# A change to a kernel

A Trainium2 kernel in Tile. Each change is traced through the code before it is run; then its result is given, and at the end why.

## The inputs

From the reference program:

~~~python
D_MODEL = 1024
BATCH = 1
SEQ = 1024
DEPTH = 1
N_MIXERS = 3
EPS = 1e-6
ATTN_GROUPS = ((128, 1), (512, 4), (2048, 16))
ATTN_N_GROUPS = len(ATTN_GROUPS)
ATTN_HEADS_PER_GROUP = 8
ATTN_HEAD_DIM = 64
ATTN_BLOCK = 128
ATTN_GROUP_WIDTH = ATTN_HEADS_PER_GROUP * ATTN_HEAD_DIM
ATTN_IN_WIDTH = ATTN_N_GROUPS * 3 * ATTN_GROUP_WIDTH
CONV_CHANNELS = D_MODEL
CONV_WIDTH = 31
HGRN_EXPAND = 128
HGRN_HEADS = D_MODEL // HGRN_EXPAND
HGRN_KEY_DIM = HGRN_HEADS * HGRN_EXPAND
HGRN_HEAD_V = D_MODEL // HGRN_HEADS
HGRN_VALUE_DIM = HGRN_HEADS * HGRN_HEAD_V
HGRN_CHUNK = 64
FFN_HIDDEN = 2816
FFN_CONV_WIDTH = 3
N_ATTN_LAYERS = len(range(0, DEPTH, N_MIXERS))
N_CONV_LAYERS = len(range(1, DEPTH, N_MIXERS))
N_HGRN_LAYERS = len(range(2, DEPTH, N_MIXERS))
kernel_name = "hybrid_dilated_attn_conformer_hgrn2_trunk"
_drawn_inputs = setup_inputs
def setup_inputs(seed: int = 0) -> dict:
    key = jax.random.key(seed)
    ks = iter(jax.random.split(key, 32))
    D = D_MODEL
    F2 = 2 * FFN_HIDDEN
    def nrm(shape, scale):
        return scale * jax.random.normal(next(ks), shape, jnp.float32)
    def gain(shape):
        return 1.0 + nrm(shape, 0.02)
    return {
        "x": nrm((BATCH, SEQ, D), 1.0),
        "mixer_norm": gain((DEPTH, D)),
        "ffn_norm": gain((DEPTH, D)),
        "attn_w_in": nrm((N_ATTN_LAYERS, D, ATTN_IN_WIDTH), D ** -0.5),
        "attn_q_gain": gain((N_ATTN_LAYERS, ATTN_N_GROUPS, ATTN_HEAD_DIM)),
        "attn_k_gain": gain((N_ATTN_LAYERS, ATTN_N_GROUPS, ATTN_HEAD_DIM)),
        "attn_w_out": nrm((N_ATTN_LAYERS, ATTN_GROUP_WIDTH, D), ATTN_GROUP_WIDTH ** -0.5),
        "conv_w_in": nrm((N_CONV_LAYERS, D, 2 * CONV_CHANNELS), D ** -0.5),
        "conv_b_in": nrm((N_CONV_LAYERS, 2 * CONV_CHANNELS), 0.02),
        "conv_dw_w": nrm((N_CONV_LAYERS, CONV_WIDTH, CONV_CHANNELS), CONV_WIDTH ** -0.5),
        "conv_dw_b": nrm((N_CONV_LAYERS, CONV_CHANNELS), 0.02),
        "conv_ln_g": gain((N_CONV_LAYERS, CONV_CHANNELS)),
        "conv_ln_b": nrm((N_CONV_LAYERS, CONV_CHANNELS), 0.02),
        "conv_w_out": nrm((N_CONV_LAYERS, CONV_CHANNELS, D), CONV_CHANNELS ** -0.5),
        "conv_b_out": nrm((N_CONV_LAYERS, D), 0.02),
        "hgrn_w_in": nrm((N_HGRN_LAYERS, D, 2 * HGRN_KEY_DIM + 2 * HGRN_VALUE_DIM), D ** -0.5),
        "hgrn_lb_logits": nrm((DEPTH, HGRN_KEY_DIM), 1.0),
        "hgrn_norm_g": gain((N_HGRN_LAYERS, HGRN_VALUE_DIM)),
        "hgrn_w_out": nrm((N_HGRN_LAYERS, HGRN_VALUE_DIM, D), HGRN_VALUE_DIM ** -0.5),
        "ffn_w_up": nrm((DEPTH, D, F2), D ** -0.5),
        "ffn_conv_w": nrm((DEPTH, FFN_CONV_WIDTH, F2), FFN_CONV_WIDTH ** -0.5),
        "ffn_conv_b": nrm((DEPTH, F2), 0.02),
        "ffn_w_down": nrm((DEPTH, FFN_HIDDEN, D), FFN_HIDDEN ** -0.5),
    }
def setup_inputs(seed=0):
    import zlib
    import numpy as np
    out = dict(_drawn_inputs(seed))
    spreads = {}
    factors = {'mixer_norm': 8.0,
     'ffn_norm': 3.78,
     'attn_q_gain': 8.0,
     'attn_k_gain': 8.0,
     'ffn_conv_b': 3.773}
    for name, (base, spread) in spreads.items():
        noise = np.random.default_rng([zlib.crc32(name.encode()), seed]).standard_normal(out[name].shape)
        drawn = base * np.exp(spread * noise) if base else spread * noise
        out[name] = __import__('jax').numpy.asarray(drawn.astype(out[name].dtype))
    for name, factor in factors.items():
        out[name] = (out[name] * factor).astype(out[name].dtype)
    return out
~~~

## The kernel

This version passes the check below.

~~~python
from contextlib import ExitStack
import concourse.bass as bass
import concourse.tile as tile
from concourse import mybir
from concourse.masks import make_identity
from concourse._compat import with_exitstack
F32 = mybir.dt.float32
F32R = mybir.dt.float32r
I32 = mybir.dt.int32
AF = mybir.ActivationFunctionType
ALU = mybir.AluOpType
AX = mybir.AxisListType
PSUM = bass.MemoryType.PSUM
DRAM = bass.MemoryType.DRAM
P = 128
S = 1024
D = 1024
KT = D // P
NH = 8
DH = 64
GW = NH * DH
DIL = (1, 4, 16)
F = 2816
NF = F // P
EPS = 1e-6
NEG = -1e30
WA = 12
WB = 12
LA = 2
T0 = 4
T = [-.55, 1.1, 1.2, 2.7, 3.05, 5.05, 6.5, 7.5, 7.6, 8.5, 9.5, 8.6]
@with_exitstack
def trunk(ctx: ExitStack, tc: tile.TileContext, x, mixer_norm, ffn_norm, w_in, q_gain, k_gain,
          w_out, w_up, conv_w, conv_b, w_down, out):
    nc = tc.nc
    const = ctx.enter_context(tc.tile_pool(name="const", bufs=1))
    hh = const.tile([P, KT, S], F32R, name="hh")
    hl = const.tile([P, KT, S], F32R, name="hl")
    ident = const.tile([P, P], F32, name="ident")
    make_identity(nc, ident)
    gbc = const.tile([P, D], F32, name="gbc")
    half = const.tile([P, 8], F32, name="half")
    nc.gpsimd.memset(half, -0.5)
    mask = const.tile([P, 2, P], F32, name="mask")
    nc.gpsimd.memset(mask, 0.0)
    nc.gpsimd.affine_select(out=mask[:, 0], in_=mask[:, 0], compare_op=ALU.is_ge, fill=NEG, base=0,
                            pattern=[[1, P]], channel_multiplier=-1)
    nc.gpsimd.affine_select(out=mask[:, 1], in_=mask[:, 1], compare_op=ALU.is_ge, fill=NEG, base=0,
                            pattern=[[-1, P]], channel_multiplier=1)
    mask2 = const.tile([P, P], F32, name="mask2")
    par = const.tile([P, P], I32, name="par")
    nc.gpsimd.iota(par, pattern=[[1, P]], base=0, channel_multiplier=1)
    nc.vector.tensor_scalar(par, par, 1, None, op0=ALU.bitwise_and)
    nc.vector.tensor_scalar(mask2, par, NEG, None, op0=ALU.mult)
    nc.gpsimd.affine_select(out=mask2, in_=mask2, compare_op=ALU.is_ge, fill=NEG, base=0,
                            pattern=[[-1, P]], channel_multiplier=1)
    gains = const.tile([P, 6], F32, name="gains")
    cw = const.tile([P, 4, 2 * NF], F32, name="cw")
    grow = const.tile([6, P], F32, name="grow")
    dram = ctx.enter_context(tc.tile_pool(name="dram", bufs=1, space=DRAM))
    ud = {(g, hf): dram.tile([S, 264], F32, name=f"ud{g}{hf}") for g in range(3) for hf in range(2)}
    od = dram.tile([S, GW], F32, name="od")
    small = ctx.enter_context(tc.tile_pool(name="small", bufs=4))
    def rstd(ss, n, count):
        t = small.tile([P, 8], F32, name="ms")
        r = small.tile([P, 8], F32, name="rs")
        nc.gpsimd.tensor_scalar(t[:, :n], ss, 1.0 / count, EPS, op0=ALU.mult, op1=ALU.add)
        nc.gpsimd.tensor_tensor(r[:, :n], t[:, :n], half[:, :n], op=ALU.pow)
        return r[:, :n]
    pw = tc.tile_pool(name="pw", bufs=1, side="left", reuse_waits="tile")
    AW = pw.__enter__()
    pa = tc.tile_pool(name="pa", bufs=1, side="right", reuse_waits="tile")
    A = pa.__enter__()
    ppa = tc.tile_pool(name="ppa", bufs=1, space=PSUM, reuse_waits="tile")
    PA = ppa.__enter__()
    class Normed:
        def __init__(self, i, xt):
            self.i, self.xt = i, xt
            self.n = A.tile([P, D], F32, name="xn", tag="sm", bufs=2)
            ss = small.tile([P, 1], F32, name="ss1")
            nc.scalar.activation(self.n, xt, AF.Square, accum_out=ss)
            self.r = rstd(ss, 1, D)
        def scale(self):
            nc.vector.scalar_tensor_tensor(self.n, self.xt, self.r, gbc, op0=ALU.mult, op1=ALU.mult)
        def turn(self, q):
            pt = PA.tile([P, 4, P], F32, name="xT", tag="s", bufs=2)
            for j in range(4):
                kt = 4 * q + j
                nc.tensor.transpose(pt[:, j], self.n[:, kt * P:(kt + 1) * P], ident)
            dst = (slice(None), slice(4 * q, 4 * q + 4), slice(self.i * P, (self.i + 1) * P))
            nc.scalar.copy(hh[dst], pt)
            nc.vector.tensor_sub(hl[dst], pt, hh[dst].bitcast(F32))
    def toks(g, t, c):
        if g == 0:
            return t[..., c * P:(c + 1) * P]
        if g == 1:
            r, b = divmod(c, 2)
            return t[..., b * 512 + r:(b + 1) * 512:4]
        return t[..., c::8]
    def rows(g, t, c):
        if g == 0:
            return t[c * P:(c + 1) * P, :]
        if g == 1:
            r, b = divmod(c, 2)
            return t[b * 512:(b + 1) * 512, :].rearrange("(n r) c -> r n c", r=4)[r]
        return t.rearrange("(n r) c -> r n c", r=8)[c]
    units = [(0, 0), (1, 0), (2, 0), (1, 1), (2, 1), (0, 1)]
    last = {2: 0, 5: 1}
    Ws = {}
    def load_x(i):
        xt = A.tile([P, D], F32, name="xt", tag="wraw", bufs=2)
        nc.sync.dma_start(xt, x[i * P:(i + 1) * P, :])
        return xt
    def load_w(u, kt):
        g, hf = units[u]
        raw = AW.tile([P, 3, 256], F32, name="raw", bufs=3)
        src = w_in[kt * P:(kt + 1) * P, g * 3 * GW:(g + 1) * 3 * GW]
        nc.sync.dma_start(raw, src.rearrange("p (t c) -> p t c", t=3)[:, :, hf * 256:(hf + 1) * 256])
        w = AW.tile([P, 2, 768], F32R, name="w", bufs=WA)
        rv = raw.rearrange("p t c -> p (t c)")
        nc.scalar.copy(w[:, 0], rv)
        (nc.vector if kt % 2 else nc.gpsimd).tensor_sub(w[:, 1], rv, w[:, 0].bitcast(F32))
        Ws[u, kt] = w
    class Block:
        def __init__(self, u, n):
            self.u = u
            self.g, self.hf = units[u]
            self.c = n
            self.has_prev = n > 0 if self.g == 0 else self.g == 1 and n % 2 == 1
            self.prev = None
            self.pT = {}
        def project(self, k):
            if k == 0:
                self.qk = PA.tile([P, 512], F32, name="qk", bufs=2)
            if k == 2:
                self.vp = PA.tile([P, 256], F32, name="vp", bufs=1)
            if k < KT:
                a, b = toks(self.g, hh[:, k], self.c), toks(self.g, hl[:, k], self.c)
                w = Ws[self.u, k]
                nc.tensor.matmul(self.qk, a, w[:, 0, :512], start=k == 0, stop=False)
                nc.tensor.matmul(self.qk, a, w[:, 1, :512], start=False, stop=False)
                nc.tensor.matmul(self.qk, b, w[:, 0, :512], start=False, stop=k == KT - 1)
            k -= 2
            if k >= 0:
                a, b = toks(self.g, hh[:, k], self.c), toks(self.g, hl[:, k], self.c)
                w = Ws[self.u, k]
                nc.tensor.matmul(self.vp, a, w[:, 0, 512:], start=k == 0, stop=False)
                nc.tensor.matmul(self.vp, a, w[:, 1, 512:], start=False, stop=False)
                nc.tensor.matmul(self.vp, b, w[:, 0, 512:], start=False, stop=k == KT - 1)
        def norm(self):
            sq = A.tile([P, 512], F32, name="sq", bufs=1)
            nc.scalar.activation(sq, self.qk, AF.Square)
            ss = small.tile([P, 8], F32, name="ss8")
            nc.vector.tensor_reduce(ss, sq.rearrange("p (h d) -> p h d", d=DH), axis=AX.X, op=ALU.add)
            self.r = rstd(ss, 8, DH)
        def scale(self):
            self.qn = A.tile([P, 8, DH], F32, name="qn", bufs=2)
            nc.vector.tensor_tensor(self.qn, self.qk.rearrange("p (h d) -> p h d", d=DH),
                                    self.r[:, :, None].to_broadcast([P, 8, DH]), op=ALU.mult)
        def values(self):
            self.v = v = A.tile([P, 4, 2, DH], F32R, name="v", bufs=4)
            vv = self.vp.rearrange("p (h d) -> p h d", h=4)
            nc.scalar.copy(v[:, :, 0], vv)
            nc.vector.tensor_sub(v[:, :, 1], vv, v[:, :, 0].bitcast(F32))
        def kept(self):
            self.kT = kT = A.tile([P, 2, 2, 2 * P], F32R, name="kT", bufs=3)
            if self.has_prev:
                for z in range(2):
                    nc.gpsimd.tensor_copy(kT[:, z, :, :P], self.prev.kT[:, z, :, P:])
        def heads_T(self):
            g = self.g
            tr = PA.tile([P, 4, P], F32, name="tr", tag="tr", bufs=2)
            for j in range(4):
                nc.tensor.transpose(tr[:, j], self.qn[:, 2 * j:2 * j + 2], ident)
            self.qT = qT = A.tile([P, 2, 2, P], F32R, name="qT", bufs=2)
            kT = self.kT
            gq, gk = gains[:, g:g + 1], gains[:, 3 + g:4 + g]
            nc.scalar.activation(qT[:, 0], tr[:, 0:2], AF.Copy, scale=gq)
            nc.vector.scalar_tensor_tensor(qT[:, 1], tr[:, 0:2], gq, qT[:, 0].bitcast(F32),
                                           op0=ALU.mult, op1=ALU.subtract)
            kc = kT[:, :, :, P:]
            nc.scalar.activation(kc[:, 0], tr[:, 2:4], AF.Copy, scale=gk)
            nc.vector.scalar_tensor_tensor(kc[:, 1], tr[:, 2:4], gk, kc[:, 0].bitcast(F32),
                                           op0=ALU.mult, op1=ALU.subtract)
        def scores(self):
            g, hf, c = self.g, self.hf, self.c
            self.lo = lo = 0 if self.has_prev else P
            self.nk = 2 if self.has_prev else 1
            sc = [PA.tile([P, 2, 2 * P], F32, name=f"s{e}", tag="s", bufs=2) for e in range(2)]
            for p in range(2):
                for n, (zq, zk) in enumerate(((0, 0), (0, 1), (1, 0))):
                    for e in range(2):
                        hd = slice(e * DH, (e + 1) * DH)
                        nc.tensor.matmul(sc[e][:, p, lo:], self.qT[hd, zq, p], self.kT[hd, zk, p, lo:],
                                         start=n == 0, stop=n == 2)
            if self.u not in last:
                st = A.tile([P, 264], F32, name="ust", bufs=3)
            else:
                self.mt = A.tile([P, 3, 264], F32, name="mt", bufs=2)
                for z, gg in enumerate([gg for gg in range(3) if gg != g]):
                    nc.sync.dma_start(self.mt[:, z], rows(g, ud[gg, hf], c))
                st = self.mt[:, 2]
            self.st = st
            self.sm = sm = A.tile([P, 4, 2 * P], F32, name="sm", tag="sm", bufs=2)
            m = mask.rearrange("p a b -> p (a b)")[:, lo:] if g < 2 else mask2
            for h in range(4):
                p, e = divmod(h, 2)
                nc.vector.tensor_tensor_reduce(
                    out=sm[:, h, lo:], in0=sc[e][:, p, lo:], in1=m, op0=ALU.add, op1=ALU.min,
                    scale=-1.0, scalar=3e38, accum_out=st[:, 256 + h:257 + h])
                nc.scalar.activation(sm[:, h, lo:], sm[:, h, lo:], AF.Exp, scale=-1.0,
                                     bias=st[:, 256 + h:257 + h], accum_out=st[:, 260 + h:261 + h])
        def weights_T(self, p):
            lo, nk = self.lo, self.nk
            pt = PA.tile([P, 2, nk, P], F32, name="pt", tag="tr", bufs=2)
            for e in range(2):
                for j in range(nk):
                    nc.tensor.transpose(pt[:, e, j], self.sm[:, 2 * p + e, lo + j * P:lo + (j + 1) * P],
                                        ident)
            self.pT[p] = pT = A.tile([P, 2, 2, nk, P], F32R, name="pT", tag="pt", bufs=2)
            nc.scalar.copy(pT[:, 0], pt)
            nc.vector.tensor_sub(pT[:, 1], pt, pT[:, 0].bitcast(F32))
        def attend(self, p):
            g, hf, c = self.g, self.hf, self.c
            nk, pT, st = self.nk, self.pT[p], self.st
            vs = (self.prev.v, self.v) if self.has_prev else (self.v,)
            if p == 0:
                self.uo = PA.tile([P, 4, 2, DH], F32, name="u", bufs=1)
            uo = self.uo
            for e in range(2):
                h = 2 * p + e
                for j in range(nk):
                    nc.tensor.matmul(uo[:, h], pT[:, 0, e, j], vs[j][:, h],
                                     start=j == 0, stop=False)
                    nc.tensor.matmul(uo[:, h, 0], pT[:, 1, e, j], vs[j][:, h, 0],
                                     start=False, stop=j == nk - 1)
            if p == 0:
                return
            nc.vector.tensor_reduce(st[:, 0:256].rearrange("p (h d) -> p h d", h=4),
                                    uo.rearrange("p h z d -> p h d z"), axis=AX.X, op=ALU.add)
            if self.u in last:
                self.merge()
            else:
                nc.sync.dma_start(rows(g, ud[g, hf], c), st)
        def merge_weights(self):
            if self.u not in last:
                return
            mt = self.mt
            nm = small.tile([P, 4], F32, name="nm")
            neg, sums = mt[:, :, 256:260], mt[:, :, 260:264]
            nc.vector.tensor_reduce(nm, neg.rearrange("p g h -> p h g"), axis=AX.X, op=ALU.min)
            e = small.tile([P, 3, 4], F32, name="e")
            nc.vector.tensor_tensor(e, nm[:, None, :].to_broadcast([P, 3, 4]), neg, op=ALU.subtract)
            nc.scalar.activation(e, e, AF.Exp)
            z3 = small.tile([P, 3, 4], F32, name="z3")
            nc.gpsimd.tensor_tensor(z3, e, sums, op=ALU.mult)
            z = small.tile([P, 4], F32, name="z")
            nc.gpsimd.tensor_add(z, z3[:, 0], z3[:, 1])
            nc.gpsimd.tensor_add(z, z, z3[:, 2])
            self.e, self.z = e, z
        def merge_others(self):
            if self.u not in last:
                return
            mt = self.mt
            rz = small.tile([P, 4], F32, name="rz")
            nc.vector.reciprocal(rz, self.z)
            self.f = f = small.tile([P, 3, 4], F32, name="f")
            nc.gpsimd.tensor_tensor(f, self.e, rz[:, None, :].to_broadcast([P, 3, 4]), op=ALU.mult)
            self.o3 = o3 = A.tile([P, 2, 4, DH], F32, name="o3", bufs=1)
            for gg in range(2):
                nc.gpsimd.tensor_tensor(o3[:, gg], mt[:, gg, 0:256].rearrange("p (h d) -> p h d", h=4),
                                        f[:, gg, :, None].to_broadcast([P, 4, DH]), op=ALU.mult)
            nc.gpsimd.tensor_add(o3[:, 0], o3[:, 0], o3[:, 1])
        def merge(self):
            hf = self.hf
            o = A.tile([P, 4, DH], F32, name="o", bufs=2)
            nc.vector.tensor_tensor(o, self.st[:, 0:256].rearrange("p (h d) -> p h d", h=4),
                                    self.f[:, 2, :, None].to_broadcast([P, 4, DH]), op=ALU.mult)
            nc.gpsimd.tensor_add(o, o, self.o3[:, 0])
            self.o = o.rearrange("p h d -> p (h d)")
            if self is not blocks[-1]:
                nc.sync.dma_start(rows(self.g, od, self.c)[:, hf * 256:(hf + 1) * 256], self.o)
    plan = []
    def at(t, f, *args):
        plan.append((t, len(plan), f, args))
    xs = {}
    def get_x(i):
        xs[i] = load_x(i)
        if i == 0:
            nc.sync.dma_start(gbc, mixer_norm.to_broadcast([P, D]))
    def first(i):
        xs[i] = Normed(i, xs[i])
    def tp_gains():
        for t in range(2):
            nc.sync.dma_start(grow[0:3, t * DH:(t + 1) * DH], q_gain)
            nc.sync.dma_start(grow[3:6, t * DH:(t + 1) * DH], k_gain)
        tp = PA.tile([P, 512], F32, name="tp", tag="tr", bufs=2)
        nc.tensor.transpose(tp[:, :6], grow, ident[:6, :6])
        nc.vector.tensor_scalar(gains[:, 0:3], tp[:, 0:3], DH ** -0.5, None, op0=ALU.mult)
        nc.vector.tensor_copy(gains[:, 3:6], tp[:, 3:6])
    blocks = [Block(u, n) for u in range(6) for n in range(8)]
    for i in range(8):
        at(8 * i - 12 if i else -20, get_x, i)
        at(8 * i - 8.5 if i > 1 else -19 + 15.45 * i, first, i)
        at(8 * i - 5.5 if i else -18, lambda i: xs[i].scale(), i)
        at(8 * i - 3.5 if i else -17, lambda i: xs[i].turn(0), i)
        at(8 * i - 3.4 if i else -16.9, lambda i: xs[i].turn(1), i)
    at(2.5, tp_gains)
    SP = WA - KT
    for u in range(6):
        for kt in range(KT):
            if u == 0:
                at(-4 + kt * 0.1, load_w, u, kt)
            elif kt < SP:
                at(64 * u - 32 + 4 * kt, load_w, u, kt)
            else:
                at(64 * u - KT + (kt - SP) + 2 + .9, load_w, u, kt)
    for i, b in enumerate(blocks):
        b.prev = blocks[i - 1] if b.has_prev else None
        for k in range(KT + 2):
            at(8 * i + k, b.project, k)
        e = 8 * i + 8
        at(e + T[0], b.norm)
        at(e + T[1], b.values)
        at(e + T[2], b.kept)
        at(e + T[3], b.scale)
        at(e + T[4], b.heads_T)
        at(e + T[5], b.scores)
        at(e + T[6], b.weights_T, 0)
        at(e + T[7], b.weights_T, 1)
        at(e + T[8], b.merge_weights)
        at(e + T[9], b.attend, 0)
        at(e + T[10], b.attend, 1)
        at(e + T[11], b.merge_others)
    Bs = {}
    wo = {}
    N = 8 * len(blocks)
    def load_wo(kt):
        wo[kt] = A.tile([P, D], F32, name="wraw", tag="wraw", bufs=2)
        nc.sync.dma_start(wo[kt], w_out[kt * P:(kt + 1) * P, :])
    def second_phase():
        nonlocal pw
        pw.__exit__(None, None, None)
        pw = tc.tile_pool(name="pb", bufs=1, side="left", reuse_waits="tile")
        Bs["B"] = B = pw.__enter__()
        Bs["x1"] = [None] * 8
        nc.sync.dma_start(gbc, ffn_norm.to_broadcast([P, D]))
    def split_wo(kt):
        wo[kt] = split(wo[kt], nc.vector if kt % 2 else nc.gpsimd)
        if kt < 2:
            load_wo(kt + 2)
    def split(raw, eng):
        B = Bs["B"]
        h = B.tile(list(raw.shape), F32R, name="wh", tag="w", bufs=WB)
        l = B.tile(list(raw.shape), F32R, name="wl", tag="w", bufs=WB)
        nc.scalar.copy(h, raw)
        eng.tensor_sub(l, raw, h.bitcast(F32))
        return h, l
    def load_x1(i):
        Bs["x1"][i] = Bs["B"].tile([P, D], F32, name=f"x1_{i}", tag="x1", bufs=8)
        tc.keep_in_program_order(nc.sync.dma_start(Bs["x1"][i], x[i * P:(i + 1) * P, :]))
    ols, oTs, ys, n2 = {}, {}, {}, {}
    def load_o(i):
        ol = A.tile([P, GW], F32, name="ol", tag="qn", bufs=2)
        w = GW if i < 7 else 256
        nc.sync.dma_start(ol[:, :w], od[i * P:(i + 1) * P, :w])
        ols[i] = ol
    def turn_o(i):
        tr = PA.tile([P, 4, P], F32, name="otr", tag="tr", bufs=2)
        for j in range(4):
            src = blocks[-1].o[:, (j - 2) * P:(j - 1) * P] if i == 7 and j > 1 else ols[i][:, j * P:(j + 1) * P]
            nc.tensor.transpose(tr[:, j], src, ident)
        oTs[i] = oT = A.tile([P, 2, 4, P], F32R, name="oT", tag="pt", bufs=2)
        nc.scalar.copy(oT[:, 0], tr)
        nc.vector.tensor_sub(oT[:, 1], tr, oT[:, 0].bitcast(F32))
    def out_project(i, hf):
        y = PA.tile([P, 512], F32, name="y", tag="qk", bufs=2)
        oT = oTs[i]
        cs = slice(hf * 512, (hf + 1) * 512)
        for kt in range(4):
            wh, wl = wo[kt]
            nc.tensor.matmul(y, oT[:, 0, kt], wh[:, cs], start=kt == 0, stop=False)
            nc.tensor.matmul(y, oT[:, 0, kt], wl[:, cs], start=False, stop=False)
            nc.tensor.matmul(y, oT[:, 1, kt], wh[:, cs], start=False, stop=kt == 3)
        x1 = Bs["x1"][i]
        nc.vector.tensor_add(x1[:, cs], x1[:, cs], y)
    at(N - 12, load_wo, 0)
    at(N - 11.9, load_wo, 1)
    at(N + 1.05, second_phase)
    for kt in range(4):
        at(N + 1.2 + 0.7 * kt, split_wo, kt)
    for i in range(8):
        t = N + T0 + 6 * i
        at(t - 6.5, load_o, i)
        at(t - 0.3, load_x1, i)
        at(t - 1.2, turn_o, i)
        at(t, out_project, i, 0)
        at(t + 3, out_project, i, 1)
        at(t + 3.1, lambda i: n2.update({i: Normed(i, Bs["x1"][i])}), i)
        at(t + 6.4, lambda i: n2[i].scale(), i)
        at(t + 9.2, lambda i: n2[i].turn(0), i)
        at(t + 9.3, lambda i: n2[i].turn(1), i)
    ET = mybir.EngineType
    ctx.enter_context(tc.manual_schedule(engines={ET.PE, ET.Activation, ET.DVE, ET.Pool}))
    for _, _, f, args in sorted(plan, key=lambda x: x[:2]):
        f(*args)
    ppa.__exit__(None, None, None)
    pa.__exit__(None, None, None)
    B, x1 = Bs["B"], Bs["x1"]
    pc = tc.tile_pool(name="pc", bufs=1, side="right", reuse_waits="tile")
    E = pc.__enter__()
    ppb = tc.tile_pool(name="ppb", bufs=1, space=PSUM, reuse_waits="tile")
    PB = ppb.__enter__()
    crow = E.tile([2 * NF, 4, P], F32, name="crow")
    nc.sync.dma_start(crow[:, 0:3], conv_w.rearrange("k (j p) -> j k p", p=P))
    nc.sync.dma_start(crow[:, 3], conv_b.rearrange("o (j p) -> (o j) p", p=P))
    C = 2
    NC = NF // C
    tasks = []
    for c in range(NC):
        a, b = c * C, c * C + 1
        if c < NC - 1:
            tasks += [("up", a)] + [("down", c - 1, i) for i in range(8) if c] + \
                [("up", NF + a), ("up", b), ("up", NF + b)]
        else:
            tasks += [("up", a), ("up", NF + a)] + [("down", c - 1, i) for i in range(4)] + \
                [("up", b), ("up", NF + b)] + [("down", c - 1, i) for i in range(4, 8)] + \
                [("down", c, i) for i in range(8)]
    need = []
    for t in tasks:
        if t[0] == "up":
            need.append(t)
        elif t[2] == 0:
            need += [("wd", t[1] * C), ("wd", t[1] * C + 1)]
    have = {}
    nxt = [0]
    def fetch(upto):
        while nxt[0] <= min(upto, len(need) - 1):
            k, j = need[nxt[0]]
            nxt[0] += 1
            if k == "up":
                src = w_up[:, j * P:(j + 1) * P].rearrange("(k p) f -> p k f", p=P)
                raw = E.tile([P, KT, P], F32, name="uraw", tag="raw", bufs=3)
            else:
                src = w_down[j * P:(j + 1) * P, :]
                raw = E.tile([P, D], F32, name="draw", tag="raw", bufs=3)
            nc.sync.dma_start(raw, src)
            have[k, j] = split(raw, nc.gpsimd)
    gates, G = {}, {}
    def up(ft):
        fetch(need.index(("up", ft)) + LA)
        wh, wl = have["up", ft]
        u = PB.tile([P, 2, 512], F32, name="u", tag="up", bufs=2)
        for t in range(2):
            for kt in range(KT):
                for n, (w, a) in enumerate(((wh, hh), (wh, hl), (wl, hh))):
                    nc.tensor.matmul(u[:, t], w[:, kt], a[:, kt, t * 512:(t + 1) * 512],
                                     start=kt == 0 and n == 0, stop=kt == KT - 1 and n == 2)
        u = u.rearrange("p a b -> p (a b)")
        c = E.tile([P, S], F32, name="c", tag="t", bufs=4)
        nc.scalar.activation(c, u, AF.Identity, scale=cw[:, 2, ft:ft + 1], bias=cw[:, 3, ft:ft + 1])
        for k in (1, 2):
            nc.vector.scalar_tensor_tensor(c[:, k:], u[:, :S - k], cw[:, 2 - k, ft:ft + 1], c[:, k:],
                                           op0=ALU.mult, op1=ALU.add)
        if ft < NF:
            nc.scalar.activation(c, c, AF.Silu)
            gates[ft] = c
            return
        j = ft - NF
        nc.vector.tensor_mul(c, gates[j], c)
        gh = E.tile([P, S], F32R, name="gh", tag="g", bufs=8)
        gl = E.tile([P, S], F32R, name="gl", tag="g", bufs=8)
        nc.scalar.copy(gh, c)
        nc.vector.tensor_sub(gl, c, gh.bitcast(F32))
        G[j] = gh, gl
    def down(c, i):
        if i == 0:
            fetch(need.index(("wd", c * C + 1)) + LA)
        ts = slice(i * P, (i + 1) * P)
        y = PB.tile([P, 2, 512], F32, name="y", tag="dn", bufs=2)
        for n in range(C):
            j = c * C + n
            (gh, gl), (wh, wl) = G[j], have["wd", j]
            for hf in range(2):
                cs = slice(hf * 512, (hf + 1) * 512)
                nc.tensor.matmul(y[:, hf], gh[:, ts], wh[:, cs], start=n == 0, stop=False)
                nc.tensor.matmul(y[:, hf], gh[:, ts], wl[:, cs], start=False, stop=False)
                nc.tensor.matmul(y[:, hf], gl[:, ts], wh[:, cs], start=False, stop=n == C - 1)
        nc.vector.tensor_add(x1[i], x1[i], y.rearrange("p a b -> p (a b)"))
        if c == NC - 1:
            nc.sync.dma_start(out[ts, :], x1[i])
    fetch(1)
    for k in range(4):
        cp = PB.tile([P, 512], F32, name="cp", tag="up", bufs=2)
        nc.tensor.transpose(cp[:, :2 * NF], crow[:, k], ident[:2 * NF, :2 * NF])
        nc.vector.tensor_copy(cw[:, k], cp[:, :2 * NF])
    for t in tasks:
        (up if t[0] == "up" else down)(*t[1:])
    ppb.__exit__(None, None, None)
    pc.__exit__(None, None, None)
    pw.__exit__(None, None, None)
_INS = ["x", "mixer_norm", "ffn_norm", "attn_w_in", "attn_q_gain", "attn_k_gain", "attn_w_out",
        "ffn_w_up", "ffn_conv_w", "ffn_conv_b", "ffn_w_down"]
_SQUEEZE = {"x", "attn_w_in", "attn_q_gain", "attn_k_gain", "attn_w_out", "ffn_w_up", "ffn_conv_w",
            "ffn_w_down"}
def kernel(**inputs):
    import numpy as np
    import concourse.bacc as bacc
    from concourse.bass_utils import run_bass_kernel_spmd
    nc = bacc.Bacc("TRN2", target_bir_lowering=False, num_devices=1, dynamic_dma_scratch_size=1024)
    arrays, args = {}, []
    for name in _INS:
        a = np.asarray(inputs[name])
        if name in _SQUEEZE:
            a = a.reshape(a.shape[1:])
        a = np.ascontiguousarray(a)
        arrays[f"in_{name}"] = a
        args.append(nc.dram_tensor(f"in_{name}", a.shape, mybir.dt.from_np(a.dtype),
                                   kind="ExternalInput").ap())
    o = nc.dram_tensor("out", (S, D), F32, kind="ExternalOutput").ap()
    with tile.TileContext(nc) as tc:
        trunk(tc, *args, o)
    r = run_bass_kernel_spmd(nc, [arrays], core_ids=[0])
    return r.results[0]["out"].reshape(1, S, D)
~~~

## The check

Each version is built for the chip and then run in the instruction-level simulator with its race detector on. The run must end, and the outputs must be finite and agree with the reference within bounds. A version can fail by a data race, a semaphore race, a deadlock, NaN or inf, wrong values, a read of memory that it has not written, or a refusal by the build. The simulator fills memory that was never written with NaN and refuses most reads of bytes that still belong to an earlier tile. Tile gives a tile its slot at its first write; tiles of one tag take their slots in the order in which the code first writes them, while other ready work may be reordered; a deadlock over slots is found when the kernel is built.

## Change 1, to the kernel above

~~~diff
--- before.py
+++ after.py
@@ -24,8 +24,8 @@
 NF = F // P
 EPS = 1e-6
 NEG = -1e30
-WA = 12
-WB = 12
+WA = 11
+WB = 10
 LA = 2
 T0 = 4
 T = [-.55, 1.1, 1.2, 2.7, 3.05, 5.05, 6.5, 7.5, 7.6, 8.5, 9.5, 8.6]
@@ -108,7 +108,7 @@
     last = {2: 0, 5: 1}
     Ws = {}
     def load_x(i):
-        xt = A.tile([P, D], F32, name="xt", tag="wraw", bufs=2)
+        xt = A.tile([P, D], F32, name="xt", tag="wraw", bufs=4)
         nc.sync.dma_start(xt, x[i * P:(i + 1) * P, :])
         return xt
     def load_w(u, kt):
@@ -194,7 +194,7 @@
                         nc.tensor.matmul(sc[e][:, p, lo:], self.qT[hd, zq, p], self.kT[hd, zk, p, lo:],
                                          start=n == 0, stop=n == 2)
             if self.u not in last:
-                st = A.tile([P, 264], F32, name="ust", bufs=3)
+                st = A.tile([P, 264], F32, name="ust", bufs=2)
             else:
                 self.mt = A.tile([P, 3, 264], F32, name="mt", bufs=2)
                 for z, gg in enumerate([gg for gg in range(3) if gg != g]):
@@ -336,7 +336,7 @@
     wo = {}
     N = 8 * len(blocks)
     def load_wo(kt):
-        wo[kt] = A.tile([P, D], F32, name="wraw", tag="wraw", bufs=2)
+        wo[kt] = A.tile([P, D], F32, name="wraw", tag="wraw", bufs=4)
         nc.sync.dma_start(wo[kt], w_out[kt * P:(kt + 1) * P, :])
     def second_phase():
         nonlocal pw
@@ -346,9 +346,7 @@
         Bs["x1"] = [None] * 8
         nc.sync.dma_start(gbc, ffn_norm.to_broadcast([P, D]))
     def split_wo(kt):
-        wo[kt] = split(wo[kt], nc.vector if kt % 2 else nc.gpsimd)
-        if kt < 2:
-            load_wo(kt + 2)
+        wo[kt] = split(wo[kt], nc.gpsimd if kt == 1 else nc.vector)
     def split(raw, eng):
         B = Bs["B"]
         h = B.tile(list(raw.shape), F32R, name="wh", tag="w", bufs=WB)
@@ -370,7 +368,7 @@
         for j in range(4):
             src = blocks[-1].o[:, (j - 2) * P:(j - 1) * P] if i == 7 and j > 1 else ols[i][:, j * P:(j + 1) * P]
             nc.tensor.transpose(tr[:, j], src, ident)
-        oTs[i] = oT = A.tile([P, 2, 4, P], F32R, name="oT", tag="pt", bufs=2)
+        oTs[i] = oT = A.tile([P, 2, 4, P], F32R, name="oT", tag="wraw", bufs=4)
         nc.scalar.copy(oT[:, 0], tr)
         nc.vector.tensor_sub(oT[:, 1], tr, oT[:, 0].bitcast(F32))
     def out_project(i, hf):
@@ -384,20 +382,19 @@
             nc.tensor.matmul(y, oT[:, 1, kt], wh[:, cs], start=False, stop=kt == 3)
         x1 = Bs["x1"][i]
         nc.vector.tensor_add(x1[:, cs], x1[:, cs], y)
-    at(N - 12, load_wo, 0)
-    at(N - 11.9, load_wo, 1)
     at(N + 1.05, second_phase)
     for kt in range(4):
-        at(N + 1.2 + 0.7 * kt, split_wo, kt)
+        at(N - 12, load_wo, kt)
+        at(N + (1.2, 1.3, 3.2, 3.3)[kt], split_wo, kt)
     for i in range(8):
         t = N + T0 + 6 * i
-        at(t - 6.5, load_o, i)
+        at(t - 8, load_o, i)
         at(t - 0.3, load_x1, i)
-        at(t - 1.2, turn_o, i)
+        at(t - 3.1, turn_o, i)
         at(t, out_project, i, 0)
         at(t + 3, out_project, i, 1)
         at(t + 3.1, lambda i: n2.update({i: Normed(i, Bs["x1"][i])}), i)
-        at(t + 6.4, lambda i: n2[i].scale(), i)
+        at(t + 5.9, lambda i: n2[i].scale(), i)
         at(t + 9.2, lambda i: n2[i].turn(0), i)
         at(t + 9.3, lambda i: n2[i].turn(1), i)
     ET = mybir.EngineType
~~~

### Trace

1. Hunks in order.
 - WA 12→11: ring `w` in `AW` and SP = WA − KT. WB 12→10: tag `w` in pool `pb`.
 - `xt`, then `wraw`: tag `wraw` goes from 2 to 4 slots of 4096 bytes.
 - `ust`: 3→2 slots of 1056 bytes.
 - `split_wo`: the late `load_wo(kt + 2)` is gone and the subtract engines change.
 - `oT`: moves from tag `pt` to tag `wraw`.
 - Times: four `load_wo` at N−12; splits at N+1.2, 1.3, 3.2, 3.3; `load_o` at t−8; `turn_o` at t−3.1; `scale` at t+5.9.

2. Does it still fit? Bytes per partition, with each tile rounded up to 32:
 - `const`: hh and hl 65536, ident 512, gbc 4096, half 32, mask 1024, mask2 512, par 512, gains 32, cw 704, grow 512, in all 73472.
 - `small`: 416 × 4 = 1664.
 - `AW`: raw 3 × 3072 = 9216 and w 11 × 6144 = 67584, in all 76800.
 - `A`: sm 8192, wraw 16384, sq 2048, qn 4096, v 8192, kT 12288, qT 4096, ust 2112, mt 6336, pt 8192, o3 2048, o 2048, in all 76032.
 - The sum is 227968. The Trainium skill gives 224 KiB active, 229376; the kernel asks for 1024 bytes of DMA scratch, which leaves about 228200. It fits by about 200 bytes.
 - `pb` then needs 8 × 4096 + 10 × 4096 = 73728, inside the 76800 that `pw` held.

3. Does WA = 11 leave a `w` tile without a slot? SP is now 3. Unit u first loads kt 0..2 at 64u−32+4kt, giving 8 + 3 = 11 live. Tile (u,3) is written at 64u−8+0+2.9 = 64u−5.1. The last read of (u−1,0) is the value matmul of the unit's last block at k = 2, time 64u−6. Tile (u,7) comes at 64u−1.1, after (u−1,4) is last read at 64u−2. Each write follows its release in code order, and (u,7) is first needed at 64u+7.

4. Does WB = 10 starve the FFN? Ten slots hold five pairs. `fetch(1)` begins with four `wo` pairs; pair `("up", 0)` takes the remaining slots, and the next pair waits for `wo` tiles last read in `out_project(7, 1)`, which is earlier code. In the middle, `down(0, 0)` fetches two ahead: wd0, wd1, up24, up3 are four pairs. In the last chunk, `up(21)` fetches wd20 while wd18, wd19, up21, up43 live, exactly five pairs. `up(43)` then fetches wd21 after up21's matmuls, again five. Ten slots are enough.

5. `ust` with two: a block first writes `st` at e+5.05 and issues the store DMA at e+9.5; the next block's first write is e+13.05. At most two tiles overlap even with the store's delay, and the wait points back to earlier work.

6. Tag `qn`: `ol0` is loaded at N−4, after block 46's last read of `qn` at N−4.95. `ol1` comes at N+2, after `turn_o(0)` at N+0.9 has read `ol0`. Block 47's `qn` at N+2.7 then sees only `ol1` beside it. `ol2` at N+8 follows `turn_o(1)` at N+6.9. These are in order. The `od` rows loaded at N−4 are rows 0..127, stored by unit 2 and block 40 long before.

7. Tag `wraw`, four slots, in code order: xt0..xt7, wo raws 0..3, oT0..oT7. The `xt` tiles: loads at 8i−12, last read in `scale` at 8i−5.5; all are released by about 50. At N−12, `at(N - 12, load_wo, kt)` fills all four slots. Each raw tile is read only by `split`: `nc.scalar.copy(h, raw)` and `eng.tensor_sub(l, raw, h.bitcast(F32))`. None is released before N+1.2.

8. When is oT0 first written? t = N + T0 + 6·0 = N+4, so `at(t - 3.1, turn_o, i)` puts it at N+0.9. Its first write is `nc.scalar.copy(oT[:, 0], tr)`. It is the fifth live tile on a tag with `bufs=4`. It needs one of the wo raws to be released, which comes with `split_wo(0)` at N+1.2 at the earliest, later in the sorted plan.

9. Can the split overtake it? The release needs the ScalarE instruction `nc.scalar.copy(h, raw)`. The plan is run under `tc.manual_schedule(engines={ET.PE, ET.Activation, ET.DVE, ET.Pool})`, whose name and the fine-grained times say that ScalarE keeps the code's order. Then the `oT` copy stands in front of the split copy on ScalarE and waits for a slot that only the split copy, behind it, can release. That is a closed cycle. The other split operand engines do not help: the VectorE or GpSimd subtract also reads `h`, which that ScalarE copy writes. The body of `manual_schedule` is not printed; if it let ready ScalarE work pass, the split would run first and the cycle would open.

10. Would an earlier slot break it? The count is not helped by `xt`, as only four slots exist and all hold wo raws. In the code before, oT0 used tag `pt` at N+2.8, and raws 2 and 3 were loaded only after a split, so no such order existed. The later tiles are fine: oT1 at N+6.9 comes after all splits.

11. Remaining places. `nc.vector` and `nc.gpsimd` subtracts of `raw` and `h` touch SBUF only, which both engines may read. `n2[i].scale()` at t+5.9 still follows `Normed` at t+3.1 and precedes `turn` at t+9.2. Tag `sm` at N+7.1 holds sm47 and xn0, two of two. `tr` at N+0.9 follows block 46's transposes and copies at N−0.5.

12. Weighing: space, `w` rings, `ust` and `qn` all close. The one fault is `wraw`: five tiles live on four slots at N+0.9, with the release behind the waiter on ScalarE's ordered queue. Under the fixed order it happens on every run and should be found while the kernel is built. The forecast is a deadlock over slots; the doubt is only how strictly the unseen schedule mode holds the order.

Verdict before the run: it deadlocks (chance of passing: 17 in 100).

### Result

The version deadlocked.

~~~text
DeadlockException: Deadlock detected!
Tile oT_6934 (needed by I-6935, InstTensorCopy from kernel.py::372) is waiting for a slot of tag 'wraw' of pool 'pa' (bufs=4); all of that tag's slots are held by wraw_6663, wraw_6665, wraw_6667, wraw_6669.
If the tiles on a line above must be live at the same time, raise bufs= for their tag or give some of them another tag.
  line 518, in kernel: with tile.TileContext(nc) as tc:
~~~

## Trying a fix

Steps 8 and 9 found it: the message's `oT_6934` (`bufs=4`, tag 'wraw', line 372) is `turn_o(0)` at N+0.9, and `wraw_6663` to `wraw_6669` are the four raws first released after N+1.2. `turn_o` at t−2.6 puts it at N+1.4, behind `split_wo(0)`.

~~~diff
--- before.py
+++ after.py
@@ -391,5 +391,5 @@
         at(t - 8, load_o, i)
         at(t - 0.3, load_x1, i)
-        at(t - 3.1, turn_o, i)
+        at(t - 2.6, turn_o, i)
         at(t, out_project, i, 0)
         at(t + 3, out_project, i, 1)
~~~

At N+1.4 `split_wo` 0 and 1 stand earlier, so oT0 waits only for earlier work; both are after block 47's last projection at N+1. `qn` of block 47 at N+2.7 still follows `turn_o(0)`, and oT0 still precedes `out_project` at N+4. `ol2` at N+8 follows `turn_o(1)` at N+7.4. No byte count changes. The doubts are the roughly 200 bytes of spare space and a fault hidden later, in the `w` ring of ten. Chance of passing: 86 in 100.

The patched version passed the check.

The run confirms that `turn_o(0)` behind the first splits ends the deadlock and that the spare bytes and the ten-slot `w` ring hold; the patched version was not run on a chip. The patch cures the fault and keeps the change but for the one planned time of `turn_o`, which still stands earlier than the t−1.2 of the code before. It gives up half a unit of planned lead in all eight calls, though only i = 0 needed it. No hunk was tested alone.

## Why change 1 failed

The case turns on the code's order under `tc.manual_schedule` together with Tile's slot rule: a first write waits for a release, and here both the waiter and the copy on which the release rests stand on ScalarE. The first rule rests on an unprinted body, but the runs bear it out. Before the change, `oT` used tag `pt`, and `load_wo(kt + 2)` followed a split.

On a chip. The build stops while the instructions are being ordered, so no program exists and nothing reaches a chip.

The trace in hindsight. The forecast was right, by the real cause. Steps 8 and 9 decided it, and both hold. One slip, harmless: step 7's "loads at 8i−12, last read in `scale` at 8i−5.5" fails for i = 0, which has −20 and −18. The space sum, 227968 bytes, the `w`, `ust` and `qn` orders and the FFN pair counts recount as stated. Step 9 leaned on the unprinted body of `manual_schedule`; the message and the pass of the patched version agree with its reading that ScalarE keeps the code's order. Step 2's limit took the 1024 scratch bytes as per partition, an assumption; the patched version, which keeps every pool size, passes the check. The trace named no second fault.

To carry over. When tiles are moved onto a tag already filled by earlier loads, place the first write of each new tile against the last read of the tile whose slot it takes. Under a schedule that keeps the code's order on an engine, a first write planned ahead of that releasing read, or of work that the read needs, on the same engine closes a cycle.
